# A change to a kernel

A Trainium2 kernel in raw Bass. Each change is traced through the code before it is run; then its result is given, and at the end why.

## The inputs

From the reference program:

~~~python
D_MODEL = 1024
BATCH = 1
SEQ = 512
DEPTH = 2
GRID_W = 64
CTX_LEN = 256
N_EVEN = (DEPTH + 1) // 2
N_ODD = DEPTH // 2
EPS = 1e-6
NA_HEADS = 8
NA_HEAD_DIM = 64
D_A = NA_HEADS * NA_HEAD_DIM
NA_WIN_H_MAX = 8
NA_WIN_W = 16
D_B = 512
CONV_WIDTH = 31
D_IN_AB = 3 * D_A + 2 * D_B
ML_HEADS = 8
ML_QK_DIM = 64
ML_V_DIM = 128
D_CQK = ML_HEADS * ML_QK_DIM
D_CV = ML_HEADS * ML_V_DIM
ML_SHORT_CONV = 5
ML_CHUNK = 128
D_IN_C = 2 * D_CQK + 2 * D_CV + 4 * ML_HEADS
ROPE_BASE = 10000.0
D_FF = ((math.ceil(8 * D_MODEL / 3) + 255) // 256) * 256
kernel_name = 'hybrid_na_conformer_mlstm_dit_block'
_drawn_inputs = setup_inputs
def setup_inputs(seed: int = 0) -> dict:
    key = jax.random.key(seed)
    ks = iter(jax.random.split(key, 40))
    nrm = lambda shape, s: jax.random.normal(next(ks), shape, jnp.float32) * s
    D = D_MODEL
    inp = {}
    inp['x'] = nrm((BATCH, SEQ, D), 1.0)
    inp['c'] = nrm((BATCH, D), 1.0)
    inp['ctx'] = nrm((BATCH, CTX_LEN, D), 1.0)
    inp['c_ctx'] = nrm((D,), 1.0)
    inp['ada_w'] = nrm((DEPTH, D, 6 * D), 0.5 * D ** -0.5)
    inp['ada_b'] = nrm((DEPTH, 6 * D), 0.02)
    inp['norm_mix_g'] = 1.0 + nrm((DEPTH, D), 0.02)
    inp['norm_ffn_g'] = 1.0 + nrm((DEPTH, D), 0.02)
    inp['ffn_w_gate'] = nrm((DEPTH, D, D_FF), D ** -0.5)
    inp['ffn_w_up'] = nrm((DEPTH, D, D_FF), D ** -0.5)
    inp['ffn_w_down'] = nrm((DEPTH, D_FF, D), D_FF ** -0.5)
    inp['ab_w_in'] = nrm((N_EVEN, D, D_IN_AB), D ** -0.5)
    inp['na_q_norm_g'] = 1.0 + nrm((N_EVEN, NA_HEAD_DIM), 0.02)
    inp['na_k_norm_g'] = 1.0 + nrm((N_EVEN, NA_HEAD_DIM), 0.02)
    inp['na_rpb'] = nrm((N_EVEN, NA_HEADS, 2 * NA_WIN_H_MAX - 1, 2 * NA_WIN_W - 1), 0.1)
    inp['conv_w'] = nrm((N_EVEN, CONV_WIDTH, D_B), CONV_WIDTH ** -0.5)
    inp['conv_b'] = nrm((N_EVEN, D_B), 0.02)
    inp['conv_ln_g'] = 1.0 + nrm((N_EVEN, D_B), 0.02)
    inp['conv_ln_b'] = nrm((N_EVEN, D_B), 0.02)
    inp['ab_w_out'] = nrm((N_EVEN, D_A + D_B, D), (D_A + D_B) ** -0.5)
    inp['ml_w_in'] = nrm((N_ODD, D, D_IN_C), D ** -0.5)
    inp['ml_conv_w'] = nrm((N_ODD, ML_SHORT_CONV, 2 * D_CQK), ML_SHORT_CONV ** -0.5)
    inp['ml_conv_b'] = nrm((N_ODD, 2 * D_CQK), 0.02)
    inp['ml_gate_b'] = jnp.concatenate([nrm((N_ODD, 2 * ML_HEADS), 0.1),
                                        3.0 + nrm((N_ODD, 2 * ML_HEADS), 0.5)], axis=-1)
    inp['ml_norm_g'] = 1.0 + nrm((N_ODD, D_CV), 0.02)
    inp['ml_w_out'] = nrm((N_ODD, D_CV, D), D_CV ** -0.5)
    return inp
def setup_inputs(seed=0):
    import zlib
    import numpy as np
    out = dict(_drawn_inputs(seed))
    spreads = {}
    factors = {'norm_mix_g': 8.0,
     'norm_ffn_g': 6.523,
     'na_q_norm_g': 8.0,
     'na_k_norm_g': 8.0,
     'na_rpb': 8.0,
     'conv_b': 8.0,
     'conv_ln_g': 24.254,
     'conv_ln_b': 25.829,
     'ml_conv_b': 64.0,
     'ml_norm_g': 64.0}
    for name, (base, spread) in spreads.items():
        noise = np.random.default_rng([zlib.crc32(name.encode()), seed]).standard_normal(out[name].shape)
        drawn = base * np.exp(spread * noise) if base else spread * noise
        out[name] = __import__('jax').numpy.asarray(drawn.astype(out[name].dtype))
    for name, factor in factors.items():
        out[name] = (out[name] * factor).astype(out[name].dtype)
    return out
~~~

## The kernel

This version passes the check below. Parts that the changes do not touch are left out, as marked.

~~~python
import concourse.bass as bass
from concourse import mybir
from contextlib import ExitStack
import numpy as np
D = 1024
KT = D // 128
LAT, CTX = 512, 256
T = LAT + CTX
F = 2816
FT = F // 128
GD_END = 59
GROUPS = ((0, 8), (8, 8), (16, 6))
GRID = 64
ROWS = LAT // GRID
WIN = 16
TAPS = 31
# ... lines 17 to 19 left out
CH = LAT // 128
NC = T // 128
R_V = 0
R_AB = R_V + 4
# ... lines 24 to 30 left out
SM = {}
# ... lines 32 to 46 left out
KB_OFF = (0, 64, 192, 320, 448)
VSLOT = {1: 0, 2: 1, 3: 2, 5: 3, 6: 4, 0: 5, 4: 6}
VPIECES = ((1, 64, 128), (2, 192, 128), (3, 320, 128), (5, 512, 128), (6, 640, 128), (0, 0, 64), (4, 448, 64))
def key_blocks(t):
    out = [(5, 0, 128), (6, 128, 128)]
    if t < 4:
        n0 = 64 if t == 0 else 128
# ... lines 54 to 75 stand in the diff
    f32, f32r = mybir.dt.float32, mybir.dt.float32r
    ACT, ALU, AX = mybir.ActivationFunctionType, mybir.AluOpType, mybir.AxisListType
    ctx = ExitStack()
    with ctx:
        def sb(name, shape, dt=f32):
            return ctx.enter_context(nc.sbuf_tensor(name, shape, dt))
        def sem(name):
            return ctx.enter_context(nc.semaphore(name))
        X = sb("X", [128, KT, T])
# ... lines 85 to 90 left out
        raw = sb("raw", [128, 2, 1024])
# ... lines 92 to 100 left out
        PS = ctx.enter_context(nc.psum_tensor("PS", [128, 8, 512], f32))
        PSf = PS[:, :, :].rearrange("p b n -> p (b n)")
        G = [PSf[:, 0:1024], PSf[:, 1024:2048]]
        x_spill = nc.dram_tensor("x_spill", (128, KT, LAT), f32, kind="Internal").ap()
        def cn(name):
            return const[:, CN[name][0]:CN[name][1]]
        def sm(name, i, n=1):
            return small[:, SM[name][0] + i:SM[name][0] + i + n]
        ident, flip, ones = cn("ident"), cn("flip"), cn("ones")
        Xf = X[:, :, :].rearrange("p k t -> p (k t)")
        def carve(base, at, *shape):
            n = int(np.prod(shape))
            v = base[:, at:at + n]
            if len(shape) == 2:
                v = v.rearrange("p (a b) -> p a b", a=shape[0])
            if len(shape) == 3:
                v = v.rearrange("p (a b c) -> p a b c", a=shape[0], b=shape[1])
            if len(shape) == 4:
                v = v.rearrange("p (a b c d) -> p a b c d", a=shape[0], b=shape[1], c=shape[2])
            return v, at + n
        ring, at = carve(scr, 0, 2, T)
        ring0 = adaw[:, :, :].rearrange("p a n -> p (a n)")[:, 0:2 * T].rearrange("p (a n) -> p a n", a=2)
        nacc, at = carve(scr, 9216, T)
        nrs, at = carve(scr, at, T)
        assert at <= NSCR
        sg, at = carve(scr, 0, T)
        ftmp, at = carve(scr, at, T)
        adaf, at = carve(scr, 2048, 4, 1024)
        adr_f, at = carve(scr, at, 512)
        adr_0 = scr[:, 8192:9216].rearrange("p (a n) -> p a n", a=2)
        SPAN = LAT + CTX + 30
# ... lines 132 to 152 stand in the diff
        qBs, at = carve(scr, at, 2, T)
        kBs, at = carve(scr, at, 2, T)
        Pb, at = carve(scr, at, 2, 2, 512)
        PTs, at = carve(scr, at, 2, 512)
        atmp, at = carve(scr, at, 16)
        assert at <= NSCR, at
        BX = (0, 448, 960)
        lnt, at = carve(h_early[:, 0], 0, 4, T)
        lnm, at = carve(h_early[:, 0], at, T)
        lno, _ = carve(h_early[:, 1], 0, 2, T)
        hsum, at = carve(Xf, 0, CH, 8, 128)
        kw, at = carve(Xf, at, 2, NC, 128)
        assert at <= KT * T
        vaug, at = carve(scr, 0, 2, NC, 129)
        qpad, at = carve(scr, at, LAT + 4)
        kpad, at = carve(scr, at, LAT + CTX + 8)
        ks, at = carve(scr, at, LAT + 4 + CTX)
        qr, at = carve(scr, at, LAT)
        kr, at = carve(scr, at, LAT)
        mt, at = carve(scr, at, LAT)
        Sst, at = carve(scr, at, 2, 6, 129)
        Eb, at = carve(scr, at, LAT)
        qs, _ = carve(scr, at, LAT)
        Pm, at = carve(scr, at, 2, LAT)
        vt1, _ = carve(scr, at, T)
        qi, at = carve(scr, at, 2, LAT)
        kqm, at = carve(scr, at, LAT)
        ib, at = carve(scr, at, LAT)
        rsel, at = carve(scr, at, LAT)
        nga, at = carve(scr, at, 96)
        assert at <= NSCR, at
        adf = adaw[:, :, :].rearrange("p a n -> p (a n)")
        gall, at = carve(adf, 0, NC, 32)
        lf, at = carve(adf, at, 2, NC, 8)
        bb, at = carve(adf, at, 2, 96)
        ga, at = carve(adf, at, 96)
        gM, at = carve(adf, at, 96)
        gcm, at = carve(adf, at, 2, 48)
        mB, at = carve(adf, at, 96)
        mA, at = carve(adf, at, 96)
        ge, at = carve(adf, at, 3, 96)
        rcol, at = carve(adf, at, 96)
        arow, at = carve(adf, at, 2, 128)
        cmrow, at = carve(adf, at, 2, 128)
        mx48, at = carve(adf, at, 2)
        dM, at = carve(adf, at, 2, 48)
        dcomb, at = carve(adf, at, 2, 6)
        den, at = carve(adf, at, 2, CH)
        ssq, at = carve(adf, at, 2, CH)
        gb, at = carve(adf, at, 32)
        assert at <= 2048, at
        nrow = arow
        eps, qg8 = sb("eps", [128, 1]), sb("qg8", [128, 1])
        wg_raw = Eb[:, 0:256]
        wg_hi, wg_lo = (v[:, 0, 0:256].rearrange("p (k n) -> p k n", k=KT) for v in (c_hi, c_lo))
        s_raw = [sem("raw0_loaded"), sem("raw1_loaded")]
        s_hi, s_lo, s_gemm = sem("w_hi_ready"), sem("w_lo_ready"), sem("product_done")
        s_gf = [sem("psum0_free"), sem("psum1_free")]
# ... lines 211 to 216 left out
        s_sz, s_adr, s_ads = sem("cond_zeroed"), sem("ada_rows_copied"), sem("ada_sums_done")
# ... lines 218 to 221 left out
        s_braw, s_vX, s_v = sem("bias_loaded"), sem("v_transposed"), sem("v_ready")
        s_zero, s_bx, s_pool = sem("zeroed"), sem("bias_masked"), sem("pool_step")
        s_sq, s_ss, s_ln, s_rs = sem("qk_square"), sem("qk_sum"), sem("qk_log"), sem("qk_rstd")
        s_S, s_neg, s_E, s_Pn = sem("scores_ready"), sem("neg_max_ready"), sem("exp_ready"), sem("probs_ready")
# ... lines 226 to 232 stand in the diff
        s_rel = sem('relu_done')
        s_PTa, s_rr = sem("probsT_full_ready"), sem("rsum_inverse")
# ... lines 235 to 252 left out
        def _(sp):
            trig = CN["cos"][0]
            scr_w = scr[:, 0:8192].rearrange("p (a n) -> p a n", a=8)
            sp.dma_start(small[:], A["small"]).then_inc(s_small, 16)
            for i in range(4):
                sp.dma_start(X[:, 2 * i:2 * i + 2], A["xT"][:, 2 * i:2 * i + 2]).then_inc(s_xp[i], 16)
            sp.dma_start(const[:, 0:trig], A["const"][:, 0:trig]).then_inc(s_const, 16)
            for i in range(4):
                if i >= 2:
                    sp.wait_ge(s_adm, 4 * (i - 1))
                for c in range(2):
                    to = 4 * (i % 2) + 2 * c
                    src = A["ada"][8 * c + 2 * i:8 * c + 2 * i + 2].rearrange("a p n -> p a n")
# ... lines 266 to 272 stand in the diff
                sp.dma_start(raw[:, p % 2], A["w"][AB_ROWS[p]]).then_inc(s_raw[p % 2], 16)
            with sp.Fori(10, NR // 2) as i:
                r = sp.snap(2 * i)
                for j in range(2):
                    src = A["w"][bass.ds(sp.snap(r + j), 1)].rearrange("a p n -> p (a n)")
                    sp.wait_ge(s_lo, r + (j - 1))
                    sp.dma_start(raw[:, j], src).then_inc(s_raw[j], 16)
        @block.gpsimd
        def _(pool):
# ... lines 282 to 284 left out
            for c in range(16):
                src = bass.AP(A["rpb"].tensor, 7 * 384 + 7 * 48 + 15 - c, [[384, 8], [-48, 64], [1, 32]])
# ... lines 287 to 289 left out
            def masks(hp):
                if hp:
                    pool.wait_ge(s_mx, 8 * hp)
                for h in range(2):
                    H, b = 2 * hp + h, bx[h]
                    for kind, first, k0, k1, kb0, kn, keep in (
                            (0, 256, 8, 16, 8, 8, "low"), (0, 320, 16, 24, 16, 16, None), (0, 320, 24, 32, 16, 16, "high"),
                            (1, 256, 0, 16, 0, 16, "low"), (1, 384, 16, 32, 16, 16, "high"),
                            (2, 256, 0, 8, 0, 16, "low"), (2, 256, 8, 16, 0, 16, None), (2, 384, 16, 24, 16, 8, "high")):
                        dst = b[:, BX[kind] + first:BX[kind] + first + 8 * kn].rearrange("p (a k) -> p a k", a=8)
                        dst = dst[:, :, k0 - kb0:k1 - kb0]
                        src = braw[:, :, H, k0:k1]
                        if keep is None:
                            i = nc.gpsimd.tensor_copy(dst, src)
                        elif keep == "low":
                            i = nc.gpsimd.affine_select(out=dst, in_=src, compare_op=ALU.is_ge, fill=-BIG, base=8 * k0 + 7,
                                                        pattern=[[0, 8], [8, k1 - k0]], channel_multiplier=-1)
                        else:
# ... lines 308 to 342 stand in the diff
                if n:
                    pool.wait_ge(s_R, n)
                row = nrow[0:48, d, None, :].to_broadcast([48, CH, 128])
                pick = ident[0:48, H:32:8][:, :, None].to_broadcast([48, CH, 128])
                nc.gpsimd.tensor_tensor(rsel[0:48].rearrange("p (c i) -> p c i", c=CH), row, pick, ALU.mult)\
                    .then_inc(s_rs2, 1)
        def split_hi(act, half, j, first=False):
            act.wait_ge(s_raw[j], 16 * half + 16)
            if not first:
                act.wait_ge(s_gemm, 2 * half + (j - 1))
# ... lines 353 to 357 left out
        def product(pe, half, j, m_hi, m_lo, cols, k_tiles=KT, first=False, part=None):
            k0, k1 = part or (0, k_tiles)
# ... lines 360 to 370 left out
            if k1 == k_tiles:
                last.then_inc(s_gemm, 1)
        BOTH = ((0, LAT), (LAT, T))
        ONLY = ((0, LAT),)
# ... lines 375 to 381 stand in the diff
        ADQ = PSf[:, 5 * 512:5 * 512 + 8]
        LAY_COLS = (BOTH, ONLY)
        SH1, SC1, G1, SH2, SC2, G2 = (8 * i for i in range(6))
        NORM_SH = (SH1, SH2, 48 + SH1, 48 + SH2)
# ... lines 386 to 393 left out
        def attn_views(c, U):
            hp, t = U // 6, U % 6
            if t < 4:
                dst = c[:, hp, 0:LAT].rearrange("p (r t c) -> p t c r", r=ROWS, t=4)[:, t]
                return dst, OT[U].rearrange("p (c r) -> p c r", c=16)
            return c[:, hp, LAT + 128 * (t - 4):LAT + 128 * (t - 3)], OT[U]
        def keys(U):
            return 256 + sum(b[2] for b in key_blocks(U % 6)[2:])
# ... lines 402 to 414 stand in the diff
            def ada_load(a):
                if a >= 18:
                    act.wait_ge(s_adm, a - 1)
                act.dma_start(adaw[:, a % 2], A["ada"][a]).then_inc(s_adl[a % 2], 16)
            def norm_square(w, k):
# ... lines 420 to 422 left out
                dst = nacc if k == 0 else norm_ring(w)[:, k % 2]
                nc.scalar.activation(dst[:, 0:cols], X[:, k, 0:cols], ACT.Square).then_inc(s_nsq, 1)
# ... lines 425 to 534 left out
            norm_hi(0, 7)
# ... lines 536 to 566 stand in the diff
                    c0 = (0, 8, 24, 40, 56)[b]
                    nc.scalar.activation(kB[:, KB_OFF[b]:KB_OFF[b] + 8 * n].rearrange("p (a c) -> p a c", a=ROWS),
                                         gr[:, :, c0:c0 + n], ACT.Copy)
# ... lines 570 to 594 stand in the diff
                if U % 6 >= 4 and U >= 2:
                    act.wait_ge(s_Tr, U - 1)
                for h in (1, 0):
                    dst = Pb[:, U % 2, h, 0:nk]
                    src = dst if U % 6 < 4 else PS[:, 4 + h, 0:256]
                    nc.scalar.activation(dst, src, ACT.Exp, bias=tmp(1, U, h), accum_out=tmp(2, U, h)).then_inc(s_E, 1)
            def probs_out(U):
                act.wait_ge(s_Tr, U + 1)
# ... lines 603 to 610 left out
            def attn_hi(U):
                act.wait_ge(s_O, U + 1)
                dst, src = attn_views(c_hi, U)
                nc.scalar.activation(dst, src, ACT.Copy).then_inc(s_ahi, 1)
            def ada_round(r):
                for a in (16 + 2 * r, 17 + 2 * r):
                    ada_load(a)
            def ada_rows_out(r):
                act.wait_ge(s_adm, 16 + 2 * r + 2)
                if r:
# ... lines 621 to 658 stand in the diff
                    probs_out(U)
                if U + 1 < NU:
# ... lines 661 to 696 stand in the diff
                    nc.scalar.activation(lnm, lnm, ACT.Exp, scale=-0.5).then_inc(s_lna, 1)
            nc.scalar.preload_act_table(ACT.Silu)
            for i in range(4):
# ... lines 700 to 702 left out
                nc.scalar.activation(lno[:, i % 2], lnt[:, i], ACT.Silu, scale=sm("ln_g", i), bias=sm("ln_b", i)).then_inc(s_lna, 1)
                act.wait_ge(s_lna, 2 * i + 3)
                nc.scalar.activation(c_hi[:, 4 + i], lno[:, i % 2], ACT.Copy).then_inc(s_lna, 1)
# ... lines 706 to 799 left out
        def _(dve):
# ... lines 801 to 935 left out
                norm_lo(0, 2 * n + 1)
# ... lines 937 to 976 stand in the diff
                V.scalar_tensor_tensor(out=dst, in0=dst, scalar=gn, in1=sq, op0=ALU.mult, op1=ALU.mult).then_inc(s_sc, 1)
            def biased_max(U):
                hp, t, nk = U // 6, U % 6, keys(U)
                dve.wait_ge(s_S, U + 1)
                if t < 4:
                    dve.wait_ge(s_bx, 16 * hp + 16)
                    if U >= 2:
                        dve.wait_ge(s_Tr, U - 1)
                    kind = (0, 1, 1, 2)[t]
                    for h in (1, 0):
                        V.tensor_tensor_reduce(out=Pb[:, U % 2, h, 0:nk], in0=PS[:, 4 + h, 0:nk],
                                               in1=bx[h][:, BX[kind]:BX[kind] + nk], scale=1.0, scalar=-3e38,
                                               op0=ALU.add, op1=ALU.max, accum_out=tmp(0, U, h)).then_inc(s_mx, 1)
                    dve.wait_ge(s_mx, biased_count(U))
                    V.tensor_scalar(tmp(1, U), tmp(0, U), -1.0, None, ALU.mult).then_inc(s_neg, 1)
                else:
# ... lines 993 to 1005 stand in the diff
                hi, _ = attn_views(c_hi, U)
                V.tensor_tensor(dst, src, hi.bitcast(f32), ALU.subtract).then_inc(s_alo, 1)
            def ln_centre(i):
                for y, m in ((convy[i][:, 0:LAT], PSf[:, 0:LAT]), (convy[i][:, 542:798], PSf[:, LAT:T])):
# ... lines 1010 to 1080 stand in the diff
            dve.wait_ge(s_lnd, 16)
# ... lines 1082 to 1167 left out
            def finish(n):
                hp, h, d = n // 4, n % 4 // 2, n % 2
                H = 2 * hp + h
# ... lines 1171 to 1302 left out
        def _(pe):
# ... lines 1304 to 1394 left out
            for n in range(4):
                pe.wait_ge(s_ada0[n], 32)
                if n >= 2:
                    pe.wait_ge(s_adr, n - 1)
# ... lines 1399 to 1404 left out
                pe.wait_ge(s_adr, n + 1)
                ada_sums(adr_0[:, n % 2], ADP[n])
                if n:
# ... lines 1408 to 1419 stand in the diff
                            last = MM(dst[:, a:b], w[:, p % 2, k], m[:, k, a:b],
                                      start=(k == 0 and n == 0), stop=(k == KT - 1 and n == 2))
                if k1 == KT:
                    last.then_inc(s_gemm, 1)
# ... lines 1424 to 1430 stand in the diff
                q, k = qBs[:, hp % 2], kBs[:, hp % 2]
                if t == 0:
                    pe.wait_ge(s_sc, 2 * hp + 2)
                if U:
                    if (U - 1) % 6 < 4:
                        pe.wait_ge(s_mx, biased_count(U - 1))
                    else:
                        pe.wait_ge(s_E, 2 * U)
                heads = (slice(0, 64), slice(64, 128))
                for h, hr in enumerate(heads):
                    last = MM(PS[:, 4 + h, 0:CTX], q[hr, 128 * t:128 * t + 128], k[hr, LAT:T], start=True, stop=True)
                if t < 4:
                    k0, k1 = KB_OFF[t], (KB_OFF + (LAT,))[t + 2]
                    for h, hr in enumerate(heads):
                        last = MM(PS[:, 4 + h, 256:256 + k1 - k0], q[hr, 128 * t:128 * t + 128], k[hr, k0:k1],
                                  start=True, stop=True)
                last.then_inc(s_S, 1)
            def transpose_probs(U):
                for h in (1, 0):
                    if U and h:
                        pe.wait_ge(s_PT, U)
                        pe.wait_ge(s_mod, 3 + min(U, ADA_R + 1))
                    elif U and U <= TAIL:
# ... lines 1454 to 1466 stand in the diff
                        f = 128 * hp + 64 * h
# ... lines 1468 to 1507 stand in the diff
                        for a, b in BOTH:
                            last = MM(PSf[:, a:b], ones, lnt[:, i, a:b], start=(i == 0), stop=(i == 3))
                    last.then_inc(s_lns, 1)
                part = slot_part(2 * U)
                if part:
                    ab_product(*part)
                attend(U)
                if 1 <= U <= ADA_R:
# ... lines 1516 to 1523 stand in the diff
                part = slot_part(2 * U + 1)
                if part:
                    ab_product(*part)
# ... lines 1527 to 1719 left out
    arrays, A = {}, {}
# ... lines 1721 to 1723 left out
        A[name] = nc.dram_tensor(f"in_{name}", a.shape, mybir.dt.from_np(a.dtype), kind="ExternalInput").ap()
# ... lines 1725 to 1729 left out
~~~

## The check

Each version is built for the chip and then run in the instruction-level simulator with its race detector on. The run must end, and the outputs must be finite and agree with the reference within bounds. A version can fail by a data race, a semaphore race, a deadlock, NaN or inf, wrong values, a read of memory that it has not written, or a refusal by the build. The simulator fills memory that was never written with NaN and refuses most reads of bytes that still belong to an earlier tile.

## Change 1, to the kernel above

~~~diff
--- before.py
+++ after.py
@@ -54,22 +54,22 @@
         n1 = 64 if t == 3 else 128
         out += sorted([(t, 256, n0), (t + 1, 256 + n0, n1)], key=lambda b: -b[2])
     return out
-AB_ORDER = tuple((kind, hp) for hp, kinds in ((0, "guqk"), (1, "gu"), (1, "qk"), (2, "gu"), (2, "qk"), (3, "gu"), (3, "qk"))
-                 for kind in kinds)
-AB_ROWS = tuple(range(4)) + tuple(R_AB + 4 * hp + "qkug".index(kind) for kind, hp in AB_ORDER)
+AB = tuple((x[0], int(x[1])) for x in "g0 u0 g1 u1 V0 q0 k0 g2 u2 V1 q1 k1 g3 u3 q2 k2 V2 q3 k3 V3".split())
+AB_P = {x: p for p, x in enumerate(AB)}
+AB_ROWS = tuple(R_V + hp if kind == "V" else R_AB + 4 * hp + "qkug".index(kind) for kind, hp in AB)
 PRE = 10
 NU = 24
-POOL_TAPS = (13, 13, 13, 9)
-DVE_TAPS = tuple(TAPS - n for n in POOL_TAPS)
-DVE_DONE = tuple(sum(DVE_TAPS[:i + 1]) for i in range(4))
-POOL_DONE = tuple(sum(2 * n - 1 for n in POOL_TAPS[:i + 1]) for i in range(4))
 SLOT_K = ((0, 3), (3, 6), (6, 8))
-Q_END = {1: 1, 7: 2, 13: 3}
-G_END = {4: 2, 10: 3}
 ADA_R = 16
 TAIL = 17
 def slot_part(s):
     return (PRE + s // 3, *SLOT_K[s % 3]) if s < 30 else None
+def ended(s):
+    return PRE + s // 3 if 0 <= s < 30 and s % 3 == 2 else None
+def finished(U):
+    return ended(2 * U), ended(2 * U - 1), ended(2 * U - 2), ended(2 * U - 3)
+def kind_of(p):
+    return AB[p] if p is not None else (None, None)
 def biased_count(U):
     return 8 * (U // 6) + 2 * min(U % 6 + 1, 4)
 def program(nc, A, out):
@@ -132,21 +132,20 @@
         glu0, at = carve(Xf, 0, SPAN + 30)
         glu1, at = carve(Xf, at, SPAN + 30)
         braw, at = carve(Xf, at, ROWS, 8, 32)
-        y2, at = carve(Xf, at, SPAN)
-        ptmp, at = carve(Xf, at, SPAN)
+        vT, at = carve(Xf, at, T)
+        adr_m, at = carve(Xf, at, 256)
         sq, at = carve(Xf, at, T)
         assert at <= KT * T
         glus = (glu0, glu1)
         c_up, c_dn = c_early[:, 0, 4 * T:8 * T], c_early[:, 1, 4 * T:8 * T]
         convy012, at = carve(c_dn, 0, 3, SPAN)
-        adr_m, at = carve(c_dn, at, 256)
+        dg, at = carve(c_dn, at, 2, 2, 128)
         assert at <= 4 * T
         bx1, at = carve(c_up, 0, 448 + 512 + 448)
         sgm, at = carve(c_up, at, T)
         convy3, _ = carve(c_up, 4 * T - SPAN, SPAN)
         assert at <= 4 * T - SPAN
         convy = [convy012[:, 0], convy012[:, 1], convy012[:, 2], convy3]
-        vT = convy3[:, 0:T]
         Vt, at = carve(scr, 0, 7, 512)
         bx0, at = carve(scr, at, 448 + 512 + 448)
         bx = (bx0, bx1)
@@ -226,7 +225,7 @@
         s_mx = sem("max_ready")
         s_Tr, s_PT, s_O, s_ahi, s_alo = (sem("probs_transposed"), sem("probsT_ready"), sem("attn_done"),
                                          sem("attn_hi_ready"), sem("attn_lo_ready"))
-        s_conv, s_pc, s_mrg = sem("conv_step"), sem("pool_conv_step"), sem("conv_merged")
+        s_conv = sem("conv_step")
         s_sc, s_sg = sem("qk_scaled"), sem("gate_sigmoid")
         s_lns, s_lnp, s_lna, s_lnd, s_cat = sem("ln_stat_done"), sem("ln_act"), sem("ln_rstd"), sem("ln_step"), sem("cat_ready")
         s_q8, s_eps, s_xpart = sem("gain_scaled"), sem("eps_set"), sem("x_latent_updated")
@@ -266,7 +265,7 @@
                     sp.dma_start(scr_w[:, to:to + 2], src).then_inc(s_ada0[i], 16)
                 if i == 0:
                     for r in range(2):
-                        sp.dma_start(raw[:, r], A["w"][r]).then_inc(s_raw[r], 16)
+                        sp.dma_start(raw[:, r], A["w"][AB_ROWS[r]]).then_inc(s_raw[r], 16)
             sp.dma_start(const[:, trig:NCN], A["const"][:, trig:NCN]).then_inc(s_const, 16)
             for p in range(2, 20):
                 sp.wait_ge(s_lo, p - 1)
@@ -308,35 +307,8 @@
                             i = nc.gpsimd.affine_select(out=dst, in_=src, compare_op=ALU.is_ge, fill=-BIG, base=120 - 8 * k0,
                                                         pattern=[[0, 8], [-8, k1 - k0]], channel_multiplier=1)
                         i.then_inc(s_bx, 1)
-            steps = [0]
-            def pool_conv(i, j0, j1):
-                src = glus[i % 2]
-                for j in range(j0, j1):
-                    tap = DVE_TAPS[i] + j
-                    w = sm("conv_w", TAPS * i + tap)
-                    if j == 0:
-                        pool.wait_ge(s_gf[1], (3, 5, 7, 9)[i])
-                        if i:
-                            pool.wait_ge(s_mrg, i)
-                        nc.gpsimd.tensor_tensor(y2, src[:, tap:tap + SPAN], w.to_broadcast([128, SPAN]), ALU.mult).then_inc(s_pc, 1)
-                        steps[0] += 1
-                        continue
-                    pool.wait_ge(s_pc, steps[0])
-                    nc.gpsimd.tensor_tensor(ptmp, src[:, tap:tap + SPAN], w.to_broadcast([128, SPAN]), ALU.mult).then_inc(s_pc, 1)
-                    pool.wait_ge(s_pc, steps[0] + 1)
-                    nc.gpsimd.tensor_tensor(y2, y2, ptmp, ALU.add).then_inc(s_pc, 1)
-                    steps[0] += 2
-            masks(0)
-            pool_conv(0, 0, POOL_TAPS[0])
-            pool_conv(1, 0, 6)
-            masks(1)
-            pool_conv(1, 6, POOL_TAPS[1])
-            pool_conv(2, 0, 4)
-            masks(2)
-            pool_conv(2, 4, POOL_TAPS[2])
-            pool_conv(3, 0, 4)
-            masks(3)
-            pool_conv(3, 4, POOL_TAPS[3])
+            for hp in range(4):
+                masks(hp)
             pool.wait_ge(s_g2, GD_END)
             for n in range(16):
                 H, d = n // 2, n % 2
@@ -375,7 +347,14 @@
         SSA = PSf[:, 2048:2048 + T]
         SSB = PSf[:, 3072:3072 + T]
         SSR = PSf[:, 1024:1024 + T]
-        AB_DST = {0: PSf[:, 0:T], 1: SSR, 2: SSB, 3: PSf[:, 0:T], 4: SSR, 5: SSB, 6: PSf[:, 0:T], 7: SSR, 8: SSB, 9: PSf[:, 0:T]}
+        def ab_dst(p):
+            return (PSf[:, 0:T], SSR, SSB)[p % 3] if p < PRE else PSf[:, 0:T]
+        def evicted(engine, p):
+            engine.wait_ge(s_gf[p % 2], p // 2 + 1)
+        def evicting(engine, p):
+            engine.wait_ge(s_gemm, p + 1)
+            if p >= 2:
+                engine.wait_ge(s_gf[p % 2], p // 2)
         OT = [PS[:, 6 if U < TAIL or U == NU - 1 else 2 + U % 2, 0:128] for U in range(NU)]
         ADP = [PSf[:, (4 + n % 2) * 512 + 8 * n:(4 + n % 2) * 512 + 8 * n + 8] for n in range(4)]
         ADM = PS[:, 7, 0:4]
@@ -402,13 +381,13 @@
         def tmp(n, U, h=None):
             at = 4 * n + 2 * (U % 2)
             return atmp[:, at:at + 2] if h is None else atmp[:, at + h:at + h + 1]
+        def v_base(i):
+            return 2048 if i == 0 else 1024
         def transpose_v(pe, i):
-            if i:
-                pe.wait_ge(s_v, 2 * i)
-            pe.wait_ge(s_gf[i % 2], i // 2 + 1)
+            evicted(pe, AB_P["V", i])
             for b, c, size in VPIECES:
-                s = VSLOT[b]
-                last = nc.tensor.transpose(PSf[0:size, 2048 + 128 * s:2176 + 128 * s], vT[:, c:c + size], ident)
+                at = v_base(i) + 128 * VSLOT[b]
+                last = nc.tensor.transpose(PSf[0:size, at:at + 128], vT[:, c:c + size], ident)
             last.then_inc(s_vX, 1)
         @block.scalar
         def _(act):
@@ -536,31 +515,30 @@
             def split_next(p):
                 split_hi(act, p // 2, p % 2)
             def v_out(i):
-                act.wait_ge(s_gemm, i + 1)
+                p = AB_P["V", i]
+                evicting(act, p)
                 if i:
                     act.wait_ge(s_vX, i)
-                g = AB_DST[i]
+                g = ab_dst(p)
                 gr = g[:, 0:LAT].rearrange("p (a c) -> p a c", a=ROWS)
                 nc.scalar.activation(vT[:, 0:64].rearrange("p (a c) -> p a c", a=8), gr[:, :, 0:8], ACT.Copy)
                 for b in range(3):
                     nc.scalar.activation(vT[:, 64 + 128 * b:192 + 128 * b].rearrange("p (a c) -> p a c", a=8),
                                          gr[:, :, 8 + 16 * b:24 + 16 * b], ACT.Copy)
                 nc.scalar.activation(vT[:, 448:512].rearrange("p (a c) -> p a c", a=8), gr[:, :, 56:64], ACT.Copy)
-                nc.scalar.activation(vT[:, LAT:T], g[:, LAT:T], ACT.Copy).then_inc(s_gf[i % 2], 1)
+                nc.scalar.activation(vT[:, LAT:T], g[:, LAT:T], ACT.Copy).then_inc(s_gf[p % 2], 1)
             def q_out(p, hp):
-                g, qB = AB_DST[p if p < PRE else 0], qBs[:, hp % 2]
-                act.wait_ge(s_gemm, p + 1)
-                act.wait_ge(s_gf[p % 2], p // 2)
+                g, qB = ab_dst(p), qBs[:, hp % 2]
+                evicting(act, p)
                 if hp >= 2:
                     act.wait_ge(s_S, 6 * hp - 6)
                 nc.scalar.activation(qB[:, 0:LAT].rearrange("p (c a) -> p a c", a=ROWS),
                                      g[:, 0:LAT].rearrange("p (a c) -> p a c", a=ROWS), ACT.Copy)
                 nc.scalar.activation(qB[:, LAT:T], g[:, LAT:T], ACT.Copy).then_inc(s_gf[p % 2], 1)
             def k_out(p, hp):
-                g, kB = AB_DST[p if p < PRE else 0], kBs[:, hp % 2]
+                g, kB = ab_dst(p), kBs[:, hp % 2]
                 gr = g[:, 0:LAT].rearrange("p (a c) -> p a c", a=ROWS)
-                act.wait_ge(s_gemm, p + 1)
-                act.wait_ge(s_gf[p % 2], p // 2)
+                evicting(act, p)
                 if hp >= 2:
                     act.wait_ge(s_S, 6 * hp - 6)
                 for b, n in enumerate((8, 16, 16, 16, 8)):
@@ -570,25 +548,34 @@
                 nc.scalar.activation(kB[:, LAT:T], g[:, LAT:T], ACT.Copy).then_inc(s_gf[p % 2], 1)
             def qk_square(p, m):
                 src = (qBs, kBs)[m % 2][:, m // 2 % 2]
-                act.wait_ge(s_gf[p % 2], p // 2 + 1)
+                evicted(act, p)
                 if m:
                     act.wait_ge(s_sc, m)
                 nc.scalar.activation(sq, src, ACT.Square).then_inc(s_sq, 1)
             def qk_rstd(m):
                 act.wait_ge(s_ss, m + 1)
-                nc.scalar.activation(sq, SSA if m == 0 else SSR, ACT.Ln, scale=1.0 / 64, bias=eps[:]).then_inc(s_ln, 1)
+                nc.scalar.activation(sq, SSA if m < 2 else SSR, ACT.Ln, scale=1.0 / 64, bias=eps[:]).then_inc(s_ln, 1)
                 act.wait_ge(s_ln, m + 1)
                 nc.scalar.activation(sq, sq, ACT.Exp, scale=-0.5).then_inc(s_rs, 1)
             def g_out(p, hp):
-                act.wait_ge(s_gemm, p + 1)
-                act.wait_ge(s_gf[p % 2], p // 2)
+                evicting(act, p)
                 if hp:
-                    act.wait_ge(s_gf[1], 2 * hp + 1)
-                nc.scalar.activation(sgm, AB_DST[p if p < PRE else 0], ACT.Copy).then_inc(s_gf[p % 2], 1)
+                    evicted(act, AB_P["u", hp - 1])
+                nc.scalar.activation(sgm, ab_dst(p), ACT.Copy).then_inc(s_gf[p % 2], 1)
             def g_sigmoid(p):
-                act.wait_ge(s_gf[p % 2], p // 2 + 1)
+                evicted(act, p)
                 nc.scalar.activation(sgm, sgm, ACT.Sigmoid).then_inc(s_sg, 1)
                 nc.scalar.preload_act_table_set(LOG_EXP)
+            def ab_out(p):
+                kind, hp = kind_of(p)
+                if kind in ("q", "k", "g"):
+                    {"q": q_out, "k": k_out, "g": g_out}[kind](p, hp)
+                if kind == "V":
+                    v_out(hp)
+            def ab_square(p):
+                kind, hp = kind_of(p)
+                if kind in ("q", "k"):
+                    qk_square(p, 2 * hp + (kind == "k"))
             def exponentials(U):
                 act.wait_ge(s_neg, U + 1)
                 nk = keys(U)
@@ -621,38 +608,34 @@
                     act.wait_ge(s_ads, 4 + r)
                 nc.scalar.activation(adr_m, PS[:, 3, 256:512], ACT.Copy).then_inc(s_adr, 1)
             split_next(2)
+            ab_out(0)
+            g_sigmoid(0)
             split_next(3)
-            v_out(0)
             split_next(4)
-            v_out(1)
+            ab_out(2)
+            g_sigmoid(2)
             split_next(5)
-            v_out(2)
             split_next(6)
-            g_out(4, 0)
-            g_sigmoid(4)
-            v_out(3)
+            ab_out(4)
+            ada_round(0)
             split_next(7)
-            ada_round(0)
+            ab_out(5)
+            qk_square(5, 0)
+            qk_rstd(0)
             split_next(8)
-            q_out(6, 0)
-            qk_square(6, 0)
-            qk_rstd(0)
+            ab_out(6)
+            qk_square(6, 1)
             split_next(9)
-            k_out(7, 0)
-            qk_square(7, 1)
+            ab_out(7)
+            qk_rstd(1)
+            g_sigmoid(7)
             split_next(10)
-            g_out(8, 1)
-            g_sigmoid(8)
-            qk_rstd(1)
-            split_next(11)
             exponentials(0)
             for U in range(NU):
-                w_b = (2 * U - 1) // 3 if U and (2 * U - 1) % 3 == 2 and U <= 15 else None
-                w_a = 2 * U // 3 if 2 * U % 3 == 2 and U <= 14 else None
-                q1 = Q_END.get(U - 1)
-                k1, k2 = Q_END.get(U - 2), Q_END.get(U - 3)
-                if k1:
-                    k_out(PRE + w_b, k1)
+                a, b, a1, b2 = finished(U)
+                if U == 0:
+                    v_out(1)
+                ab_out(b)
                 if 1 <= U <= ADA_R:
                     ada_rows_out(U - 1)
                 if U <= 15:
@@ -661,36 +644,37 @@
                     exponentials(U + 1)
                 if U > 15:
                     probs_out(U)
-                if k1:
-                    qk_square(PRE + w_b, 2 * k1 + 1)
-                if q1:
-                    qk_rstd(2 * q1)
-                if k2:
-                    qk_rstd(2 * k2 + 1)
-                if w_b is not None:
-                    split_next(PRE + 2 + w_b)
-                if U - 1 in G_END:
-                    g_sigmoid(PRE + 2 * (U - 1) // 3)
-                if U in Q_END:
-                    q_out(PRE + w_a, Q_END[U])
-                    qk_square(PRE + w_a, 2 * Q_END[U])
-                if U in G_END:
-                    g_out(PRE + w_a, G_END[U])
-                if U in (18, 19):
-                    for i in range(2 * U - 36, 2 * U - 34):
+                ab_square(b)
+                for p in (a1, b2):
+                    kind, hp = kind_of(p)
+                    if kind in ("q", "k"):
+                        qk_rstd(2 * hp + (kind == "k"))
+                if U == 0:
+                    split_next(11)
+                if b is not None:
+                    split_next(b + 2)
+                if kind_of(a1)[0] == "g":
+                    g_sigmoid(a1)
+                ab_out(a)
+                ab_square(a)
+                if U in (16, 17):
+                    for i in range(2 * U - 32, 2 * U - 30):
                         act.wait_ge(s_lnd, 2 * i + 2)
                         nc.scalar.activation(lnt[:, i, 0:LAT], convy[i][:, 0:LAT], ACT.Square).then_inc(s_lnp, 1)
                         nc.scalar.activation(lnt[:, i, LAT:T], convy[i][:, 542:798], ACT.Square).then_inc(s_lnp, 1)
                 attn_hi(U)
-                if w_a is not None:
-                    split_next(PRE + 2 + w_a)
+                if a is not None:
+                    split_next(a + 2)
                 if U + 1 < ADA_R:
                     ada_round(U + 1)
                 if U == 19:
-                    act.wait_ge(s_mrg, 4)
+                    act.wait_ge(s_conv, 4 * TAPS)
                     act.wait_ge(s_sc, 8)
+                    act.wait_ge(s_vX, 4)
+                    act.wait_ge(s_bx, 64)
+                    act.wait_ge(s_ads, 4 + ADA_R)
                     act.dma_start(X[:], A["xT"]).then_inc(s_x, 16)
-                if U == 20:
+                if U == 18:
                     act.wait_ge(s_lns, 2)
                     nc.scalar.activation(lnm, PSf[:, 0:T], ACT.Ln, scale=1.0 / 512, bias=eps[:]).then_inc(s_lna, 1)
                     act.wait_ge(s_lna, 1)
@@ -937,40 +921,34 @@
             def split_rest(p):
                 split_lo(dve, p // 2, p % 2)
             def v_in(i):
+                at = v_base(i)
                 dve.wait_ge(s_vX, i + 1)
                 V.tensor_copy(Vt[:, 0:5, 128 * i:128 * i + 128],
-                              PSf[:, 2048:2048 + 640].rearrange("p (b f) -> p b f", b=5)).then_inc(s_v, 1)
+                              PSf[:, at:at + 640].rearrange("p (b f) -> p b f", b=5)).then_inc(s_v, 1)
                 V.tensor_copy(Vt[0:64, 5:7, 128 * i:128 * i + 128],
-                              PSf[0:64, 2048 + 640:2048 + 896].rearrange("p (b f) -> p b f", b=2)).then_inc(s_v, 1)
+                              PSf[0:64, at + 640:at + 896].rearrange("p (b f) -> p b f", b=2)).then_inc(s_v, 1)
             cs = [0]
             def conv_steps(n):
                 for _ in range(n):
-                    i = next(i for i in range(4) if cs[0] < DVE_DONE[i])
-                    j = cs[0] - (DVE_DONE[i] - DVE_TAPS[i])
+                    i, j = cs[0] // TAPS, cs[0] % TAPS
                     y, src, w = convy[i], glus[i % 2][:, j:j + SPAN], sm("conv_w", TAPS * i + j)
                     if j:
                         dve.wait_ge(s_conv, cs[0])
                         V.scalar_tensor_tensor(out=y, in0=src, scalar=w, in1=y, op0=ALU.mult, op1=ALU.add)\
                             .then_inc(s_conv, 1)
                     else:
-                        dve.wait_ge(s_gf[1], (3, 5, 7, 9)[i])
+                        evicted(dve, AB_P["u", i])
                         V.tensor_scalar(y, src, w, sm("conv_b", i), ALU.mult, ALU.add).then_inc(s_conv, 1)
                     cs[0] += 1
-            def merge(i):
-                assert cs[0] >= DVE_DONE[i]
-                dve.wait_ge(s_conv, DVE_DONE[i])
-                dve.wait_ge(s_pc, POOL_DONE[i])
-                V.tensor_tensor(convy[i], convy[i], y2, ALU.add).then_inc(s_mrg, 1)
             def glu_out(p, i):
-                g, dst = AB_DST[p if p < PRE else 0], glus[i % 2]
-                dve.wait_ge(s_gemm, p + 1)
-                dve.wait_ge(s_gf[1], p // 2)
+                g, dst = ab_dst(p), glus[i % 2]
+                evicting(dve, p)
                 dve.wait_ge(s_sg, i + 1)
                 if i >= 2:
-                    dve.wait_ge(s_conv, DVE_DONE[i - 2])
-                    dve.wait_ge(s_pc, POOL_DONE[i - 2])
+                    assert cs[0] >= TAPS * (i - 1)
+                    dve.wait_ge(s_conv, TAPS * (i - 1))
                 V.tensor_tensor(dst[:, 15:15 + LAT], g[:, 0:LAT], sgm[:, 0:LAT], ALU.mult)
-                V.tensor_tensor(dst[:, 557:557 + CTX], g[:, LAT:T], sgm[:, LAT:T], ALU.mult).then_inc(s_gf[1], 1)
+                V.tensor_tensor(dst[:, 557:557 + CTX], g[:, LAT:T], sgm[:, LAT:T], ALU.mult).then_inc(s_gf[p % 2], 1)
             def qk_scale(m):
                 dst, gn = (qBs, kBs)[m % 2][:, m // 2 % 2], (qg8[:], sm("k_g", 0))[m % 2]
                 dve.wait_ge(s_rs, m + 1)
@@ -993,13 +971,13 @@
                     V.tensor_reduce(out=tmp(1, U), in_=PS[:, 4:6, 0:nk], axis=AX.X, op=ALU.max, negate=True)\
                         .then_inc(s_neg, 1)
             def normalise(U):
-                nk = keys(U)
                 dve.wait_ge(s_E, 2 * U + 2)
                 V.reciprocal(tmp(3, U), tmp(2, U)).then_inc(s_rr, 1)
                 dve.wait_ge(s_rr, U + 1)
+                if U >= 2:
+                    dve.wait_ge(s_Tr, U - 1)
                 for h in (1, 0):
-                    V.tensor_scalar(Pb[:, U % 2, h, 0:nk], Pb[:, U % 2, h, 0:nk], tmp(3, U, h), None, ALU.mult)\
-                        .then_inc(s_Pn, 1)
+                    V.tensor_scalar(dg[:, U % 2, h], ident, tmp(3, U, h), None, ALU.mult).then_inc(s_Pn, 1)
             def attn_lo(U):
                 dve.wait_ge(s_ahi, U + 1)
                 dst, src = attn_views(c_lo, U)
@@ -1010,71 +988,75 @@
                     V.scalar_tensor_tensor(out=y, in0=m, scalar=-1.0 / 512, in1=y, op0=ALU.mult, op1=ALU.add)\
                         .then_inc(s_lnd, 1)
             split_rest(2)
-            split_rest(3)
-            split_rest(4)
-            v_in(0)
-            split_rest(5)
-            v_in(1)
-            split_rest(6)
-            v_in(2)
-            split_rest(7)
             dve.wait_ge(s_q8, 1)
             dve.wait_ge(s_zero, 4)
-            glu_out(5, 0)
-            v_in(3)
+            glu_out(1, 0)
+            split_rest(3)
             conv_steps(4)
+            split_rest(4)
+            conv_steps(5)
+            glu_out(3, 1)
+            split_rest(5)
+            conv_steps(6)
+            split_rest(6)
+            conv_steps(5)
+            split_rest(7)
+            v_in(0)
+            conv_steps(5)
+            qk_scale(0)
+            conv_steps(2)
             split_rest(8)
-            conv_steps(3)
-            qk_scale(0)
+            conv_steps(6)
             split_rest(9)
-            conv_steps(6)
+            qk_scale(1)
+            conv_steps(5)
+            glu_out(8, 2)
             split_rest(10)
-            qk_scale(1)
-            conv_steps(3)
-            glu_out(9, 1)
-            split_rest(11)
             biased_max(0)
+            conv_steps(2)
             normalise(0)
-            TAPS_AT = (4, 4) + 10 * (3,) + (5, 5, 4, 4, 4)
+            conv_steps(4)
+            TAPS_AT = 6 * (5,) + 5 * (6,) + 4 * (5,)
             for U in range(NU):
-                w_b = (2 * U - 1) // 3 if U and (2 * U - 1) % 3 == 2 and U <= 15 else None
-                w_a = (2 * U - 2) // 3 if U and (2 * U - 2) % 3 == 2 and U <= 15 else None
-                if U - 2 in G_END:
-                    glu_out(PRE + w_b, G_END[U - 2])
+                a, b, a1, b2 = finished(U)
+                if kind_of(b)[0] == "u":
+                    glu_out(b, kind_of(b)[1])
                 if U + 1 < NU:
                     biased_max(U + 1)
                 taps = TAPS_AT[U] if U < len(TAPS_AT) else 0
-                if w_a is not None:
-                    split_rest(PRE + 2 + w_a)
-                    conv_steps(min(1, taps))
-                else:
-                    conv_steps(min(2, taps))
+                early = min(taps, 2)
+                for p in (a1, b2, AB_P["V", 1] if U == 1 else None):
+                    if kind_of(p)[0] == "V":
+                        v_in(kind_of(p)[1])
+                        early = 0
+                if a1 is not None or U == 0:
+                    split_rest(a1 + 2 if U else 11)
+                    early = min(taps, 1)
+                conv_steps(early)
                 if U + 1 < NU:
                     normalise(U + 1)
-                if w_b is not None:
-                    split_rest(PRE + 2 + w_b)
-                if Q_END.get(U - 1):
-                    qk_scale(2 * Q_END[U - 1])
-                if Q_END.get(U - 3):
-                    qk_scale(2 * Q_END[U - 3] + 1)
-                conv_steps(taps - min(1 if w_a is not None else 2, taps))
-                if U in (2, 7, 12, 16):
-                    merge((2, 7, 12, 16).index(U))
-                if U in (17, 18):
+                if b is not None:
+                    split_rest(b + 2)
+                for p in (a1, b2):
+                    kind, hp = kind_of(p)
+                    if kind in ("q", "k"):
+                        qk_scale(2 * hp + (kind == "k"))
+                conv_steps(taps - early)
+                if U in (15, 16):
                     dve.wait_ge(s_lns, 1)
-                    ln_centre(2 * U - 34)
-                    ln_centre(2 * U - 33)
+                    ln_centre(2 * U - 30)
+                    ln_centre(2 * U - 29)
                 if 1 <= U <= ADA_R:
                     dve.wait_ge(s_ads, 4 + U)
                     mod_add(14 + 2 * U, 2, ADM.rearrange("p (a s) -> p a s", s=2))
-                if U in (21, 22):
+                if U in (19, 20):
                     dve.wait_ge(s_lna, 2)
                     dve.wait_ge(s_lnp, 8)
-                    for i in range(2 * U - 42, 2 * U - 40):
+                    for i in range(2 * U - 38, 2 * U - 36):
                         for (a, b), y in (((0, LAT), convy[i][:, 0:LAT]), ((LAT, T), convy[i][:, 542:798])):
                             V.tensor_tensor(lnt[:, i, a:b], y, lnm[:, a:b], ALU.mult).then_inc(s_lnd, 1)
                 attn_lo(U)
-            assert cs[0] == DVE_DONE[3]
+            assert cs[0] == 4 * TAPS, cs[0]
             dve.wait_ge(s_mod, 20)
             gain(1, sm("ffn_g", 0, 8))
             dve.wait_ge(s_amod, 5)
@@ -1408,12 +1390,11 @@
                     first_pair(0, 0, (BOTH, BOTH), 2 * n - 2, 2 * n)
             first_pair(0, 0, (BOTH, BOTH), 6, 8)
             def ab_product(p, k0=0, k1=KT):
-                dst = AB_DST[p] if p < PRE else AB_DST[0]
+                dst = ab_dst(p)
                 if k0 == 0:
                     pe.wait_ge(s_lo, p + 1)
-                    before = {2: None, 3: 0, 4: 1, 5: 2, 6: 3, 7: 4, 8: 5, 9: 6}.get(p, p - 1)
-                    if before is not None:
-                        pe.wait_ge(s_gf[before % 2], before // 2 + 1)
+                    if p >= 3:
+                        evicted(pe, p - 3 if p < PRE else p - 1)
                 for k in range(k0, k1):
                     for n, (w, m) in enumerate(((w_hi, h_hi), (w_hi, h_lo), (w_lo, h_hi))):
                         for a, b in BOTH:
@@ -1424,7 +1405,7 @@
             def qk_sum(m):
                 pe.wait_ge(s_sq, m + 1)
                 for a, b in BOTH:
-                    last = MM((SSA if m == 0 else SSR)[:, a:b], cn("pair"), sq[:, a:b], start=True, stop=True)
+                    last = MM((SSA if m < 2 else SSR)[:, a:b], cn("pair"), sq[:, a:b], start=True, stop=True)
                 last.then_inc(s_ss, 1)
             def scores(U):
                 hp, t = U // 6, U % 6
@@ -1454,13 +1435,16 @@
                         pe.wait_ge(s_alo, U)
                     pe.wait_ge(s_Pn, 2 * U + 2 - h)
                     for n, (b, c, size) in enumerate(key_blocks(U % 6)):
-                        last = nc.tensor.transpose(PS[0:size, 6 + h, 128 * n:128 * n + 128], Pb[:, U % 2, h, c:c + size], ident)
+                        last = MM(PS[0:size, 6 + h, 128 * n:128 * n + 128], Pb[:, U % 2, h, c:c + size], dg[:, U % 2, h],
+                                  start=True, stop=True)
                 last.then_inc(s_Tr, 1)
             def attend(U):
                 hp = U // 6
                 pe.wait_ge(s_PT, U + 1)
                 if U > TAIL:
                     pe.wait_ge(s_alo, U - 1)
+                if U == TAIL:
+                    pe.wait_ge(s_v, 8)
                 blocks = key_blocks(U % 6)
                 for n, (b, _, size) in enumerate(blocks):
                     for h in range(2):
@@ -1468,40 +1452,43 @@
                         last = MM(OT[U][64 * h:64 * h + 64], Vt[0:size, VSLOT[b], f:f + 64],
                                   PTs[0:size, h, 128 * n:128 * n + 128], start=(n == 0), stop=(n == len(blocks) - 1))
                 last.then_inc(s_O, 1)
-            ab_product(2)
+            for p in range(2, 6):
+                ab_product(p)
             transpose_v(pe, 0)
-            ab_product(3)
-            transpose_v(pe, 1)
-            ab_product(4)
-            transpose_v(pe, 2)
-            ab_product(5)
-            transpose_v(pe, 3)
-            ab_product(6)
-            ab_product(7, 0, 4)
-            pe.wait_ge(s_v, 8)
+            ab_product(6, 0, 4)
+            pe.wait_ge(s_v, 2)
             qk_sum(0)
-            ab_product(7, 4, 8)
+            ab_product(6, 4, 8)
+            ab_product(7)
+            qk_sum(1)
             ab_product(8)
-            qk_sum(1)
+            scores(0)
             ab_product(9)
-            pe.wait_ge(s_gf[0], 5)
-            scores(0)
+            evicted(pe, 8)
             for U in range(NU):
                 if U + 1 < NU:
                     scores(U + 1)
                 transpose_probs(U)
-                m = 2 * Q_END[U - 1] if U - 1 in Q_END else 2 * Q_END[U - 3] + 1 if U - 3 in Q_END else None
-                if m:
-                    pe.wait_ge(s_adr, 4 + min(U, ADA_R))
-                    qk_sum(m)
-                if U == 17:
-                    pe.wait_ge(s_mrg, 4)
-                    pe.wait_ge(s_gf[1], 10)
+                a, b, a1, b2 = finished(U)
+                m = i = None
+                for p in (a1, b2, AB_P["V", 1] if U == 1 else None):
+                    kind, hp = kind_of(p)
+                    if kind in ("q", "k"):
+                        m = 2 * hp + (kind == "k")
+                        pe.wait_ge(s_adr, 4 + min(U, ADA_R))
+                        qk_sum(m)
+                    if kind == "V":
+                        i = hp
+                        pe.wait_ge(s_adr, 4 + min(U, ADA_R))
+                        transpose_v(pe, i)
+                if U == 15:
+                    pe.wait_ge(s_conv, 4 * TAPS)
+                    evicted(pe, 19)
                     for i in range(4):
                         MM(PSf[:, 0:LAT], ones, convy[i][:, 0:LAT], start=(i == 0), stop=(i == 3))
                         last = MM(PSf[:, LAT:T], ones, convy[i][:, 542:798], start=(i == 0), stop=(i == 3))
                     last.then_inc(s_lns, 1)
-                if U == 20:
+                if U == 18:
                     pe.wait_ge(s_lnd, 8)
                     for i in range(4):
                         pe.wait_ge(s_lnp, 2 * i + 2)
@@ -1516,8 +1503,10 @@
                     pe.wait_ge(s_adr, 4 + U)
                     ada_sums(adr_m, ADM, 2)
                 if U < ADA_R:
-                    if m:
+                    if m is not None:
                         pe.wait_ge(s_ln, m + 1)
+                    if i is not None:
+                        pe.wait_ge(s_v, 2 * i + 2)
                     for a in (16 + 2 * U, 17 + 2 * U):
                         pe.wait_ge(s_adl[a % 2], 16 * ((a - 16) // 2) + 16)
                         ada_row(adaw[:, a % 2], 3, 2 + a % 2)
~~~

### Trace

1. The diff, hunk by hunk.
 - Tables: new projection order `AB`, its inverse `AB_P`, `AB_ROWS`, `ended`, `finished`, `kind_of`. Pool tap tables and `Q_END`/`G_END` go.
 - Carves: `vT` and `adr_m` move into `Xf`, `y2`/`ptmp` go, `dg` [2,2,128] joins `c_dn`.
 - Semaphores: `s_pc`, `s_mrg` go.
 - SP: the first two weight loads use `AB_ROWS[r]`.
 - Pool: the convolution goes; four `masks` calls remain.
 - PSUM helpers: `ab_dst`, `evicted`, `evicting`, `v_base`; V transposes now land in banks 4-5 (i = 0) or 2-3.
 - ACT: evictions, sigmoids, splits and LN steps move; the X reload at U = 19 gets new waits.
 - DVE: all 31 taps per tile, no merge, `normalise` builds `dg`, LN moves two trips earlier.
 - PE: `transpose_probs` becomes a matmul by `dg`; V transposes and LN sums move into other trips; new `s_v` waits.

2. Order and slots. `AB` gives p0 g0, 1 u0, 2 g1, 3 u1, 4 V0, 5 q0, 6 k0, 7 g2, 8 u2, 9 V1, 10 q1, 11 k1, 12 g3, 13 u3, 14 q2, 15 k2, 16 V2, 17 q3, 18 k3, 19 V3. `ended(s)` is set at s = 2, 5, ..., 29. So p10 is `a` at U=1, p11 `b` at U=3, p16 `a` at U=10, p19 `b` at U=15. All 20 rows occur once.

3. Space. `Xf`: 828 + 828 + 2048 + 768 + 256 + 768 = 5496 of 6144 elements. `c_dn`: 2394 + 512 = 2906 of 3072. Both asserts hold.

4. Could `vT` overwrite X before it has been read? `v_out(0)` waits `s_gemm` 5. Product 4 waits `evicted(pe, 1)`, whose increment comes from `glu_out(1, 0)` after `dve.wait_ge(s_zero, 4)`. So vT comes after the zeroing that starts use of `Xf`. What the zeroing itself waits for is in left-out lines.

5. Eviction semaphores. `evicting(p)` waits `s_gf[p%2]` at p//2, so increments from ACT and DVE on one semaphore are chained: p6 (ACT) to 4, p8 (DVE, after 4) to 5, p10 (ACT, after 5) to 6. Both end at 10, as before. No two increments can meet one wait in the other's place.

6. Prologue. Product 6 pauses at k = 4 for `s_v` 2, then `qk_sum(0)`. `v_in(0)` follows `split_rest(7)`, which follows ACT's `split_next(7)`, needing six finished products. PE has issued p5 and `transpose_v(0)` by then. `qk_sum(1)` reuses SSA after `s_sq` 2, which follows `s_sc` 1 and so the first Ln read. `scores(0)` waits `s_sc` 2 before writing banks 4-5. No cycle appears here.

7. Taps. Before the loop: 4+5+6+5+5+2+6+5+2+4 = 44; `TAPS_AT` adds 30 + 30 + 20 = 80; the total is 124. `glu_out(8, 2)` comes at 38 (needs 31), `glu_out(13, 3)` at U=6 with 74 (needs 62). The last taps are at U=14. These counts close.

8. `dg`. The matmul gives out[k, q] = Pb[q, k] · r[q], the normalised transpose; the Trainium skill's TensorE page gives a matmul as `lhsT.T @ rhs`. `normalise(U)` waits `s_E` 2U+2 before `s_Pn`, so Pb is covered for PE; `s_Tr` U−1 protects the `dg` slot used by U−2. This part is sound.

9. V transposes in the loop, PE side. At U=1: `AB_P["V", 1]` sets i = 1, the transposes go to banks 2-3 after `s_adr` 5, and `pe.wait_ge(s_v, 2 * i + 2)` waits for 4. DVE runs `v_in(1)` at U=1, so it is met. At U=11: `a1` = 16, i = 2, wait 6; `v_in(2)` is at DVE trip 11. V3: `b2` = `ended(2U-3)` = 19 needs 2U−3 = 29, so `transpose_v(pe, 3)` is at U=16, and `attend` at U = `TAIL` = 17 waits `s_v` 8. The intended waits agree.

10. Is i what those waits assume on every trip? The name is set by `m = i = None`, and tested by `if i is not None` at the end of the trip. Between them, in the same function scope, stands `if U == 15:` with `for i in range(4):`. At U=15, `a1` = `ended(28)` = None (28 % 3 = 1) and `b2` = `ended(27)` = None (27 % 3 = 0), so i starts as None. The LN loop leaves i = 3.
 `if U < ADA_R:` is 15 < 16, true. So `pe.wait_ge(s_v, 8)` is emitted at U=15.

11. Can `s_v` reach 8 there? Each `v_in` adds 2, and V0, V1, V2 give 6. The last two come from `v_in(3)`, which first runs `dve.wait_ge(s_vX, 4)`. The fourth `s_vX` increment is the last transpose of `transpose_v(pe, 3)`, issued by PE in trip 16, behind the wait in PE's own stream. No other printed line increments `s_v`. PE waits on DVE and DVE on a later PE instruction: a closed cycle on every schedule.

12. Is U=15 reached? `s_conv` 124 is met by step 7. `evicted(pe, 19)` needs ACT's `v_out(3)` in trip 15; product 19 ended in slot 29 (PE trip 14) and `s_vX` 3 came in trip 11. PE therefore passes the LN sums and reaches the wait. The second LN loop at U=18 also leaves i = 3, but `U < ADA_R` is false there.

13. Similar name reuse elsewhere: in DVE, `for (a, b), y` follows the last use of a and b in its trip, and `finished` resets them. ACT's main body rebinds i only, which it does not test. PE's `for a, b in BOTH` comes after `finished` has been used. These are harmless.

14. X reload at U=19: conv 124, `s_sc` 8, `s_vX` 4, `s_bx` 64 (4 × 16) and `s_ads` 20 cover the readers of glu, sq, vT, braw and adr_m. It would be sound, but ACT cannot get that far.

15. V transposes dirty bank 3 columns 256:384 on partitions 0-63, which the ada row copies read; whether `ada_row` rewrites every partition is in left-out lines. That possibility stays behind the certain stall. The forecast is a deadlock: PE stops in trip 15 on `s_v` 8, with 6 the most that can arrive, because the LN loop reused the name i.

Verdict before the run: it deadlocks (chance of passing: 3 in 100).

### Result

The version deadlocked.

~~~text
DeadlockException: Deadlock detected!
simulate(): machine quiescent with 21 timeline(s) still parked — deadlock:
  core 0 I-10316: parked on SemWait { wait: SyncWait { sync_type: semaphore, id: 103, ant_name: Some("w_lo_ready"), wait_mode: sem_ge_reg, wait_value: None, wait_reg: Some("SP_tmp_114") }, receive_overhead_ns: 0 }
  core 0 I-2870: parked on SemWait { wait: SyncWait { sync_type: semaphore, id: 151, ant_name: Some("scores_ready"), wait_mode: sem_ge_imm, wait_value: Some(18), wait_reg: None }, receive_overhead_ns: 7 }
  core 0 I-321: parked on SemWait { wait: SyncWait { sync_type: semaphore, id: 181, ant_name: Some("gate_dve"), wait_mode: sem_ge_imm, wait_value: Some(59), wait_reg: None }, receive_overhead_ns: 35 }
[cut]
~~~

## Trying a fix

Steps 10 and 11 found it. `scores_ready` 18 is DVE's `biased_max(17)` waiting for `scores(17)`, behind PE's `s_v` 8; `w_lo_ready` and `gate_dve` 59 park downstream. PE's line is cut. A distinct index name survives both LN loops and leaves every intended wait standing.

~~~diff
--- before.py
+++ after.py
@@ -1471,5 +1471,5 @@
                 transpose_probs(U)
                 a, b, a1, b2 = finished(U)
-                m = i = None
+                m = v_at = None
                 for p in (a1, b2, AB_P["V", 1] if U == 1 else None):
                     kind, hp = kind_of(p)
@@ -1479,7 +1479,7 @@
                         qk_sum(m)
                     if kind == "V":
-                        i = hp
+                        v_at = hp
                         pe.wait_ge(s_adr, 4 + min(U, ADA_R))
-                        transpose_v(pe, i)
+                        transpose_v(pe, v_at)
                 if U == 15:
                     pe.wait_ge(s_conv, 4 * TAPS)
@@ -1506,6 +1506,6 @@
                     if m is not None:
                         pe.wait_ge(s_ln, m + 1)
-                    if i is not None:
-                        pe.wait_ge(s_v, 2 * i + 2)
+                    if v_at is not None:
+                        pe.wait_ge(s_v, 2 * v_at + 2)
                     for a in (16 + 2 * U, 17 + 2 * U):
                         pe.wait_ge(s_adl[a % 2], 16 * ((a - 16) // 2) + 16)
~~~

At U=15 `v_at` stays None, so PE goes on to `scores(17)` and then to `transpose_v(pe, 3)` in trip 16. The waits for 4 and 6 at U=1 and U=11 remain, and `attend(17)` still waits for 8. No space or count changes. The remaining risk is a fault hidden behind the stall: the V transposes over bank 3 columns 256:384, or the earlier LN tail. The printed waits there appear ordered, so a pass is likely. Chance of passing: 86 in 100.

The patched version passed the check.

The pass confirms that the stall was the only fault this check finds, and step 15's bank 3 doubt does not show; the patched version was not run on a chip. The patch cures the fault: it drops the `s_v` wait of trip 15 and gives up no overlap or part of the change. Assigning the two parked lines "downstream" rests partly on left-out lines and is only likely. Renaming the index of the loop under `if U == 15:` instead would have removed the same wait.

## Why change 1 failed

The deciding rule, from the code: Python fixes each wait's count while the loop is unrolled, and an engine runs its stream in order, so a wait holds everything issued behind it, here including the instruction that would lead to its count.

Before the change the name was no flag: all four V transposes stood in the prologue with `pe.wait_ge(s_v, 8)` after them, and the layer-norm loop could rebind `i` freely. The bad wait is in the instruction stream, so a chip would hang too (not run).

The trace in hindsight. The forecast was right, and steps 10 and 11 decided it. DVE likely stops a little before the `s_vX` wait that step 11 quotes, since `biased_max(17)` precedes `v_in(3)` in trip 16; the cycle is the same. Step 4 on the start of `Xf` reuse and step 15 on bank 3 rested on left-out lines. The patched version keeps the same carves, the reload waits of step 14 and the V transposes into banks 2-3, so in the simulator those doubts close; nothing is shown for a chip.

To carry over. When a change adds a flag to a Python-unrolled kernel loop, search the span between its setting and its test for any statement, a `for` included, that rebinds the name. Work out the wait emitted on a trip where the flag should be None.
